# A change to a kernel

A Trainium2 kernel in Tile for eight cores. Each change is traced through the code before it is run; then its result is given, and at the end why.

## The inputs

From the reference program:

~~~python
D_MODEL = 2048
BATCH = 1
SEQ = 256
DEPTH = 1
GDN_HEADS = 8
GDN_DK = D_MODEL // 16
GDN_DV = D_MODEL // GDN_HEADS
GDN_QK = GDN_HEADS * GDN_DK
GDN_V = GDN_HEADS * GDN_DV
CONV_WIDTH = 4
RET_HEADS = 8
RET_DK = D_MODEL // 16
RET_DV = D_MODEL // RET_HEADS
RET_QK = RET_HEADS * RET_DK
RET_V = RET_HEADS * RET_DV
ROPE_BASE = 10000.0
CHUNK = 64
D_FF = ((8 * D_MODEL // 3 + 255) // 256) * 256
EPS = 1e-6
IN_SPLITS = (2 * GDN_QK + GDN_V, GDN_V, GDN_HEADS, GDN_HEADS,
             RET_QK, RET_QK, RET_V, RET_V, D_MODEL, D_MODEL)
N_IN = sum(IN_SPLITS)
kernel_name = "hybrid_gdn_retention_gated_merge"
_drawn_inputs = setup_float32
def setup_float32(seed: int = 0) -> dict:
    key = jax.random.key(0)
    ks = jax.random.split(key, 16)
    f32 = jnp.float32
    x = jax.random.normal(ks[0], (BATCH, SEQ, D_MODEL), f32)
    norm1_w = 1.0 + 0.02 * jax.random.normal(ks[1], (DEPTH, D_MODEL), f32)
    w_in = jax.random.normal(ks[2], (DEPTH, D_MODEL, N_IN), f32) * D_MODEL ** -0.5
    conv_w = jax.random.normal(ks[3], (DEPTH, CONV_WIDTH, 2 * GDN_QK + GDN_V), f32) * CONV_WIDTH ** -0.5
    a_log = jnp.log(jax.random.uniform(ks[4], (DEPTH, GDN_HEADS), f32, 1.0, 16.0))
    dt = jnp.exp(jax.random.uniform(ks[5], (DEPTH, GDN_HEADS), f32, float(np.log(1e-3)), float(np.log(1e-1))))
    dt_bias = dt + jnp.log(-jnp.expm1(-dt))
    gdn_norm_w = 1.0 + 0.02 * jax.random.normal(ks[6], (DEPTH, GDN_DV), f32)
    ret_norm_w = 1.0 + 0.02 * jax.random.normal(ks[7], (DEPTH, RET_V), f32)
    w_out = jax.random.normal(ks[8], (DEPTH, D_MODEL, D_MODEL), f32) * D_MODEL ** -0.5
    norm2_w = 1.0 + 0.02 * jax.random.normal(ks[9], (DEPTH, D_MODEL), f32)
    w_gate = jax.random.normal(ks[10], (DEPTH, D_MODEL, D_FF), f32) * D_MODEL ** -0.5
    w_up = jax.random.normal(ks[11], (DEPTH, D_MODEL, D_FF), f32) * D_MODEL ** -0.5
    w_down = jax.random.normal(ks[12], (DEPTH, D_FF, D_MODEL), f32) * D_FF ** -0.5
    norm_f_w = 1.0 + 0.02 * jax.random.normal(ks[13], (D_MODEL,), f32)
    return {"x": x, "norm1_w": norm1_w, "w_in": w_in, "conv_w": conv_w, "a_log": a_log,
            "dt_bias": dt_bias, "gdn_norm_w": gdn_norm_w, "ret_norm_w": ret_norm_w,
            "w_out": w_out, "norm2_w": norm2_w, "w_gate": w_gate, "w_up": w_up,
            "w_down": w_down, "norm_f_w": norm_f_w}
def setup_float32(seed=0):
    import zlib
    import numpy as np
    out = dict(_drawn_inputs(seed))
    spreads = {}
    factors = {'norm1_w': 3.097,
     'gdn_norm_w': 26.863,
     'ret_norm_w': 26.787,
     'norm2_w': 12.971,
     'norm_f_w': 7.703}
    for name, (base, spread) in spreads.items():
        noise = np.random.default_rng([zlib.crc32(name.encode()), seed]).standard_normal(out[name].shape)
        drawn = base * np.exp(spread * noise) if base else spread * noise
        out[name] = __import__('jax').numpy.asarray(drawn.astype(out[name].dtype))
    for name, factor in factors.items():
        out[name] = (out[name] * factor).astype(out[name].dtype)
    return out
def setup_inputs():
    return {k: jnp.asarray(v).astype(jnp.bfloat16) for k, v in setup_float32(0).items()}
~~~

## The kernel

This version passes the check below. Parts that the changes do not touch are left out, as marked.

~~~python
import heapq
from collections import deque
from contextlib import ExitStack, nullcontext
import numpy as np
import ml_dtypes
import concourse.bass as bass
import concourse.tile as tile
from concourse import mybir
BF = mybir.dt.bfloat16
F32 = mybir.dt.float32
A = mybir.AluOpType
AF = mybir.ActivationFunctionType
PE = mybir.EngineType.PE
CORES = ("core_a", "core_b", "hbm")
EPS = 1e-6
FLIGHT = 4
D = 2048
FF = 704
def input_shard_spec():
    col = (None, None, CORES)
    return {
        "w_out": col,
        "w_gate": col,
        "w_up": col,
        "w_down": col,
        "ret_norm_w": (None, CORES),
        "norm2_w": (None, CORES),
        "norm_f_w": (CORES,),
    }
# ... lines 30 to 32 left out
    lev = np.zeros((128, 128), np.float32)
# ... lines 34 to 37 left out
    small = np.concatenate([lev, lev.T], 1)
# ... lines 39 to 51 left out
class Pacer:
    def __init__(self):
        self.t = 0.0
        self.jobs = deque()
        self.due = []
        self.n = 0
    def at(self, delay, fn):
        self.n += 1
        heapq.heappush(self.due, (self.t + delay, self.n, fn))
    def _due(self):
        while self.due and self.due[0][0] <= self.t:
            heapq.heappop(self.due)[2]()
    def add(self, *jobs):
        self.jobs.extend(jobs)
    def step(self):
        self._due()
        while self.jobs:
            try:
                self.t += next(self.jobs[0])
                return True
            except StopIteration:
                self.jobs.popleft()
                self._due()
        return False
    def fill(self, ns):
        end = self.t + ns
        while self.t < end and self.step():
            pass
    def until(self, cond):
        while not cond():
            if not self.step():
                if cond() or not self.due:
                    break
                t, _, fn = heapq.heappop(self.due)
                self.t = max(self.t, t)
                fn()
def kernel(tc: tile.TileContext, ins: dict, outs: list) -> None:
# ... lines 89 to 96 left out
    V, S_, P_, T = nc.vector, nc.scalar, nc.gpsimd, nc.tensor
    pace = Pacer()
    with (
        tc.sbuf_pool(name="keep", bufs=1) as kp,
        tc.sbuf_pool(name="wpool", bufs=1) as wp,
        tc.sbuf_pool(name="work", bufs=1) as wk,
        tc.sbuf_pool(name="rot", bufs=2) as rt,
# ... lines 104 to 107 left out
    ):
        mixall = [kp.tile([128, 8, 256], BF, name=f"mixall{t}") for t in range(2)]
        hall = [kp.tile([128, 8, 256], BF, name=f"hall{t}") for t in range(2)]
        hss = [kp.tile([128, 8, 2], BF, name=f"hss{t}") for t in range(2)]
        wab = kp.tile([128, 8, 32], BF, name="wab")
        shared = mixall + hall + hss + [wab]
        with tc.collective(
            replica_groups=[list(range(8))], shared_outs=[s[:] for s in shared], sems=7
        ) as cc:
            def gather(idx, dst, src, cc=cc, ns=3000):
                inc = cc.remote_dma_broadcast_einops(
                    dst[:], src, remote_sem=cc.sems[idx], repeat="R p f -> S p R f"
                )
                cc.wait_inc(cc.sems[idx], inc, acquire=[dst[:]], expected_ns=ns)
            rows1 = wk.tile([16, 128], BF, name="rows1")
            ident_t = wk.tile([128, 128], BF, name="ident")
            V.memset(ident_t[:], 0.0)
            with tc.high_priority():
                P_.affine_select(
                    out=ident_t[:],
                    in_=ident_t[:],
# ... lines 129 to 134 left out
            ident = ident_t[:]
            xt = [wp.tile([128, D], BF, name=f"x{t}", offset=110592 + 4096 * t) for t in range(2)]
            sp_last = [None]
            def spq(dst, src):
                with tc.issue_after(sp_last[0].ins) if sp_last[0] else nullcontext():
                    sp_last[0] = nc.sync.dma_start(dst, src)
                return sp_last[0]
            def load_x(hf):
                for t in range(2):
                    (S_.dma_start if t > hf else spq)(
                        xt[t][:, hf * 1024 : (hf + 1) * 1024],
                        x[0, t * 128 : (t + 1) * 128, hf * 1024 : (hf + 1) * 1024],
                    )
            S_.dma_start(rows1[0:16, :], ins["norm1_w"][0, :].rearrange("(k c) -> k c", c=128))
            load_x(0)
            stream = []
            def bulk(dst, src, flight=4):
                d = spq(dst, src)
                if len(stream) >= flight:
                    tc.add_manual_dep(
# ... lines 155 to 162 left out
                return d
            pid = nc.partition_id()
            wc = wp.tile([128, 16, 768], BF, name="wc", offset=0)
            wt = wp.tile([128, 16, 1280], BF, name="wt", offset=24576)
            def load_in(dst, c0, off, n, ks=(0, 8), step=8):
                for k0 in ks:
                    bulk(
                        dst[:, k0 : k0 + step, c0 : c0 + n],
                        w_in[0, k0 * 128 : (k0 + step) * 128, bass.ds(off + pid * n, n)].rearrange(
                            "(k p) c -> p k c", p=128
                        ),
                    )
            load_in(wc, 256, 2048, 256, (0, 4), 4)
            wab_own = wk.tile([128, 2, 16], BF, name="wab_own")
            spq(
                wab_own[:],
                w_in[0, bass.ds(pid * 256, 256), 6144:6160].rearrange("(k p) c -> p k c", p=128),
            )
            alog_b = wk.tile([128, 2], BF, name="alog_b")
            P_.dma_start(alog_b[:, 1:2], ins["dt_bias"][0:1, bass.ds(pid, 1)].to_broadcast([128, 1]))
            P_.dma_start(alog_b[:, 0:1], ins["a_log"][0:1, bass.ds(pid, 1)].to_broadcast([128, 1]))
            gather(6, wab, wab_own[:].rearrange("p k c -> p (k c)"), ns=500)
            load_x(1)
            load_in(wc, 0, 1024, 128, (0, 4), 4)
            rows2 = wk.tile([4, 512], BF, name="rows2")
            for d0, c0, m in ((0, 1024, 128), (128, 0, 128), (256, 2048, 256)):
                P_.dma_start(rows2[:, d0 : d0 + m], ins["conv_w"][0, :, bass.ds(pid * m + c0, m)])
            load_in(wc, 0, 1024, 128, (8, 12), 4)
            small = wk.tile([128, 256], BF, name="small")
            spq(small[:], small_d[:, :])
            lev, levT = (small[:, 128 * i : 128 * i + 128] for i in range(2))
            load_in(wc, 256, 2048, 256, (8, 12), 4)
            load_in(wt, 0, 8208, 256)
            rotab = wk.tile([128, 769], BF, name="rotab")
# ... lines 197 to 199 left out
            load_in(wc, 640, 7184, 128)
            spq(rotab[:, 512:769], heads_d[bass.ds(pid, 1), :, :].rearrange("o p c -> p (o c)"))
            load_in(wt, 256, 4096, 256)
            gw = wk.tile([128, 256], BF, name="gw")
            rw = wk.tile([128, 256], BF, name="rw")
            rows3 = wk.tile([2, 128], BF, name="rows3")
            spq(gw[:], ins["gdn_norm_w"][0:1, :].to_broadcast([128, 256]))
            spq(rw[:], ins["ret_norm_w"][0:1, :].to_broadcast([128, 256]))
            spq(rows3[:], ins["norm2_w"][0, :].rearrange("(k c) -> k c", c=128))
            load_in(wt, 512, 12304, 256)
            load_in(wt, 768, 10256, 256)
            load_in(wt, 1024, 14352, 256)
            wo = wk.tile([128, 16, 256], BF, name="wo")
# ... lines 213 to 217 left out
            warm = wp.tile([128, 512], BF, name="warm", offset=118784)
            V.memset(warm[:], 0.0)
            warm_ps = pd.tile([128, 512], F32, name="dps")
            for _ in range(6):
                T.matmul(warm_ps[:], warm[:, 0:128], warm[:], start=True, stop=True)
            cst = wk.tile([128, 4], F32, name="cst")
            neghalf = cst[:, 0:2]
            P_.memset(neghalf, -0.5)
            P_.memset(cst[:, 2:3], 1.0)
            ones = wk.tile([128, 1], BF, name="ones")
            P_.memset(ones[:], 1.0)
            S_.preload_act_table_set("natural_log_exp_and_others")
            rk_i = [None]
            def rsqrt(out_, in_, n):
                rk_i[0] = P_.tensor_tensor(out_, in_, cst[:, 0:n], A.pow)
            cols1 = wk.tile([128, 16], F32, name="cols1")
            uT = wp.tile([128, 16, 256], BF, name="uT", offset=118784)
            st = wk.tile([128, 12], F32, name="st")
            ms, rs1, hr1 = st[:, 4:6], st[:, 6:8], st[:, 8:10]
            def xhalf(hf, t):
                half = xt[t][:, hf * 1024 : (hf + 1) * 1024]
                sq = wp.tile([128, 1024], BF, name=f"sq{hf}{t}", offset=65536 + 2048 * (2 * hf + t))
                acc = st[:, 2 * hf + t : 2 * hf + t + 1]
                ts = slice(t * 128, (t + 1) * 128)
                nv = 8 if hf else 5
                tp = pm.tile([128, nv, 128], BF, name="pmt")
                ta = pd.tile([128, 8 - nv, 128], BF, name="dps") if nv < 8 else None
                if hf + t == 0:
                    rows_ps = pm.tile([128, 16], BF, name="pmt")
                    T.transpose(rows_ps[:], rows1[0:16, :], ident[0:16, 0:16])
                    V.tensor_copy(cols1[:], rows_ps[:])
                for kk in range(8):
                    o_ = tp[:, kk, :] if kk < nv else ta[:, kk - nv, :]
                    T.transpose(o_, half[:, kk * 128 : (kk + 1) * 128], ident)
                ev = V.tensor_tensor(
                    uT[:, hf * 8 : hf * 8 + nv, ts],
                    tp[:],
                    cols1[:, hf * 8 : hf * 8 + nv].unsqueeze(2).to_broadcast([128, nv, 128]),
                    A.mult,
                )
                if hf == 0 and t:
                    with tc.issue_after(ev.ins):
                        V.tensor_tensor_reduce(sq[:], half, half, 1.0, 0.0, A.mult, A.add, acc)
                elif hf == 0:
                    S_.activation(sq[:], half, AF.Square, accum_out=acc)
                for kk in range(nv, 8):
                    k = hf * 8 + kk
                    last["ua"] = S_.activation(
                        uT[:, k, ts], ta[:, kk - nv, :], AF.Copy, scale=cols1[:, k : k + 1]
                    )
                if hf:
                    with tc.issue_after(last["ua"].ins):
                        last["sq"] = S_.activation(sq[:], half, AF.Square, accum_out=acc)
            last = {}
            xhalf(0, 0)
            xhalf(0, 1)
            def job_c(c0s, evacs):
                pss = [pd.tile([128, 256], F32, name="dps") for _ in c0s]
                for h4 in range(4):
                    for c0, ps in zip(c0s, pss):
                        for k in range(h4 * 4, h4 * 4 + 4):
                            T.matmul(
                                ps[:], wc[:, k, c0 : c0 + 128], uT[:, k, :], start=(k == 0), stop=(k == 15)
                            )
                            yield 131
                for ps, ev in zip(pss, evacs):
                    ev(ps)
            def job_t(t, c0, ev):
                ps = pd.tile([128, 256], F32, name="dps")
                for k in range(16):
                    T.matmul(
                        ps[:],
                        uT[:, k, t * 128 : (t + 1) * 128],
                        wt[:, k, c0 : c0 + 256],
                        start=(k == 0),
                        stop=(k == 15),
                    )
                    yield 131
                ev(ps)
            late = {}
            def ev_v(j):
                def f(ps):
                    late["v", j] = scaled(ps, last.get("X4", last["ksT"]) if j else last["kacc_i"])
                return f
            vjob = job_c([256, 384], [ev_v(0), ev_v(1)])
            for n, t in ((8, 0), (4, 1)):
                for _ in range(n):
                    next(vjob)
                xhalf(1, t)
            for _ in range(4):
                next(vjob)
            with tc.high_priority():
                V.tensor_tensor(ms, st[:, 0:2], st[:, 2:4], A.add)
                V.tensor_scalar(ms, ms, 1.0 / D, EPS, A.mult, A.add)
                rsqrt(rs1, ms, 2)
                V.tensor_scalar(hr1, rs1, 0.5, None, A.mult)
            def pair_of(src, n, name):
                hl = wk.tile([128, 2 * n], BF, name=name)
                V.tensor_copy(hl[:, 0:n], src)
                last["pair"] = V.tensor_tensor(hl[:, n : 2 * n], src, hl[:, 0:n], A.subtract)
                return hl
            def spread(ps, hl, n, c, rhs):
                for i in range(2):
                    col = hl[:, i * n + c : i * n + c + 1]
                    T.matmul(ps, col.to_broadcast([128, 128]), rhs, start=(i == 0), stop=(i == 1))
            with tc.high_priority():
                rs1_hl = pair_of(rs1, 2, "rs1hl")
            xo = wk.tile([128, 2, 256], BF, name="xo")
            for t in range(2):
                P_.tensor_copy(xo[:, t, :], xt[t][:, bass.ds(pid * 256, 256)])
            rrow = wk.tile([128, 256], F32, name="rrow")
            cols = wk.tile([128, 16], F32, name="cols")
            ksT = wk.tile([128, 256], BF, name="ksT")
            qsT = wk.tile([128, 256], BF, name="qsT")
            vsT = wk.tile([128, 2, 256], BF, name="vsT")
            def scaled(ps, after=None):
                pp = rt.tile([128, 256], F32, name="pp", bufs=3)
                with tc.high_priority(), tc.issue_after(after.ins) if after else nullcontext():
                    V.tensor_tensor(pp[:], ps[:], rrow[:], A.mult)
                return pp
            def conv(pp, r0, after=None):
                acc = rt.tile([128, 256], F32, name="cacc", bufs=3)
                w3 = cols[:, r0 + 3 : r0 + 4]
                if r0 and not after:
                    S_.activation(acc[:], pp[:], AF.Copy, scale=w3)
                else:
                    with tc.issue_after(after.ins) if after else nullcontext():
                        V.tensor_scalar(acc[:], pp[:], w3, None, A.mult)
                for j in range(1, 4):
                    w = cols[:, r0 + 3 - j : r0 + 4 - j]
                    with tc.issue_after(last["ghl"].ins) if j == 2 and not r0 else nullcontext():
                        i = V.scalar_tensor_tensor(
                            acc[:, j:256], pp[:, 0 : 256 - j], w, acc[:, j:256], A.mult, A.add
# ... lines 351 to 353 left out
                return acc
            def conv_silu(pp, r0, dst, after=None):
                acc = conv(pp, r0, after)
                with tc.issue_after(last["tab"].ins):
                    S_.activation(dst, acc[:], AF.Silu)
            def ev_k(ps):
                last["k_ps"] = ps
            def k_side(ps):
                rr_ps = pm.tile([128, 256], F32, name="pmt")
                for t in range(2):
                    spread(rr_ps[:, t * 128 : (t + 1) * 128], rs1_hl, 2, t, ident)
                with tc.high_priority():
                    last["rr"] = V.tensor_copy(rrow[:], rr_ps[:])
                    last["kpp"] = scaled(ps)
            def ev_q(ps):
                late["q"] = scaled(ps, last.get("X4"))
# ... lines 370 to 372 left out
            cv_ps = pm.tile([128, 16], BF, name="pmt")
# ... lines 374 to 377 left out
            ab_ps = pm.tile([128, 2, 16], F32, name="pmt")
            def ab_mm(t):
                for k in range(16):
                    T.matmul(
                        ab_ps[:, t, :],
                        uT[:, k, t * 128 : (t + 1) * 128],
                        wab[:, k // 2, (k % 2) * 16 : (k % 2 + 1) * 16],
                        start=(k == 0),
                        stop=(k == 15),
                    )
# ... lines 388 to 391 left out
            alog = wk.tile([128, 2], F32, name="alog")
            with tc.issue_after(last["sq"].ins):
                S_.copy(alog[:], alog_b[:])
            ab = wk.tile([128, 2, 2], F32, name="ab")
# ... lines 396 to 402 left out
            gs = wk.tile([128, 26], F32, name="gs")
# ... lines 404 to 423 left out
            th = wk.tile([128, 256], F32, name="th")
# ... lines 425 to 430 left out
            rot = [wk.tile([128, 256], BF, name=f"rot{s}") for s in range(2)]
            sc = wk.tile([128, 384], BF, name="sc")
            ready = set()
            pend = []
            def when(keys, fn):
                if all(k in ready for k in keys):
                    fn()
                else:
                    pend.append((keys, fn))
            at_t = {}
            def mark(key):
                ready.add(key)
                at_t[key] = pace.t
                for it in [p for p in pend if all(k in ready for k in p[0])]:
                    pend.remove(it)
                    it[1]()
            def ev_r(s):
                def f(ps):
                    raw = rt.tile([128, 256], BF, name="rraw", bufs=1)
                    hold = nullcontext() if s or "ZY" not in last else tc.issue_after(last["ZY"].ins)
                    with nullcontext() if s else tc.high_priority(), hold:
                        V.tensor_tensor(raw[:], ps[:], rrow[:], A.mult)
                    t1 = rt.tile([128, 256], BF, name="rt1", bufs=1)
                    P_.tensor_tensor(t1[:], raw[:], rotab[:, 0:256], A.mult)
                    t2 = rt.tile([128, 256], BF, name="rt2", bufs=2)
                    if s:
                        V.scalar_tensor_tensor(
                            t2[0:64, :], raw[64:128, :], -1.0, rotab[64:128, 256:512], A.mult, A.mult
                        )
                        V.tensor_tensor(t2[64:128, :], raw[0:64, :], rotab[0:64, 256:512], A.mult)
                        V.tensor_tensor(rot[s][:], t1[:], t2[:], A.add)
                    else:
                        P_.tensor_tensor(t2[0:64, :], raw[64:128, :], rotab[64:128, 256:512], A.mult)
                        P_.tensor_tensor(t2[64:128, :], raw[0:64, :], rotab[0:64, 256:512], A.mult)
                        P_.tensor_tensor(rot[s][0:64, :], t1[0:64, :], t2[0:64, :], A.subtract)
                        P_.tensor_tensor(rot[s][64:128, :], t1[64:128, :], t2[64:128, :], A.add)
                    ready.add(s)
                    if 0 in ready and 1 in ready:
                        pace.at(3900, scores)
                return f
            def scores():
                rq, rk_ = rot
                sc_ps = pm.tile([128, 384], F32, name="pmt")
                T.matmul(sc_ps[:, 0:256], rk_[:, 0:128], rq[:], start=True, stop=True)
                T.matmul(sc_ps[:, 256:384], rk_[:, 128:256], rq[:, 128:256], start=True, stop=True)
                V.tensor_tensor(sc[:, 0:256], sc_ps[:, 0:256], rotab[:, 512:768], A.mult)
                V.tensor_tensor(sc[:, 256:384], sc_ps[:, 256:384], rotab[:, 512:640], A.mult)
                ready.add("sc")
                for fn in waiting:
                    pace.at(2200, fn)
            waiting = []
            rv = [wk.tile([128, 256], BF, name=f"rv{t}") for t in range(2)]
            pb = [wk.tile([128, 256], BF, name=f"pb{t}") for t in range(2)]
            def ev_rv(t):
                def f(ps):
                    S_.activation(rv[t][:], ps[:], AF.Copy, scale=st[:, 6 + t : 7 + t])
                    if "sc" in ready:
                        pace.at(1500, lambda: ob(t))
                    elif t == 0:
                        waiting.append(lambda: ob(0))
                    else:
                        waiting.append(lambda: pace.at(5000, lambda: ob(1)))
                return f
            def ob(t):
                ob_ps = pm.tile([128, 256], F32, name="pmt")
# ... lines 496 to 500 left out
                with tc.high_priority() if t == 0 else nullcontext():
                    bst = rt.tile([128, 6], F32, name="bst")
                    V.bn_stats(bst[:], ob_ps[:])
                    mv = rt.tile([128, 4], F32, name="mv")
# ... lines 505 to 507 left out
                    obn = rt.tile([128, 256], BF, name="obn")
# ... lines 509 to 511 left out
            gt = [[wk.tile([128, 256], BF, name=f"gt{i}{t}") for i in range(4)] for t in range(2)]
            m1 = [wk.tile([128, 256], BF, name=f"m1{t}") for t in range(2)]
            def ev_g(t, i):
                def f(ps):
                    if i % 2 == 0:
                        S_.activation(gt[t][i][:], ps[:], AF.Silu, scale=st[:, 6 + t : 7 + t])
                    else:
                        S_.activation(gt[t][i][:], ps[:], AF.Tanh, scale=st[:, 8 + t : 9 + t])
                    if i == 1:
                        P_.tensor_tensor(m1[t][:], gt[t][0][:], gw[:], A.mult)
                        P_.tensor_tensor(gt[t][1][:], gt[t][1][:], m1[t][:], A.mult)
                        P_.tensor_tensor(m1[t][:], gt[t][1][:], m1[t][:], A.add)
                        mark(("m1", t))
                    if i == 3:
                        mx = rt.tile([128, 256], BF, name="mx")
                        def send():
                            mx_ps = pm.tile([128, 256], BF, name="pmt")
                            for j in range(2):
                                T.transpose(
                                    mx_ps[:, j * 128 : (j + 1) * 128], mx[:, j * 128 : (j + 1) * 128], ident
                                )
                            mxT = wk.tile([128, 256], BF, name=f"mxT{t}")
                            with tc.high_priority():
                                S_.copy(mxT[:], mx_ps[:])
                            gather(t, mixall[t], mxT[:])
                            pace.at((3400, 4500)[t], lambda: out_proj(t))
                        def mix():
                            with tc.high_priority():
                                V.scalar_tensor_tensor(
                                    gt[t][2][:], gt[t][3][:], 1.0, gt[t][2][:], A.add, A.mult
                                )
                                V.tensor_tensor(mx[:], gt[t][0][:], gt[t][2][:], A.add)
                            pace.at(max(at_t["ga", t] + 2300, at_t["pb", t] + 3100, pace.t + (1350, 1600)[t]) - pace.t, send)
                        when([("ga", t), ("sb", t)], mix)
                    if i == 2:
                        def gate_b():
                            with tc.high_priority() if t == 0 else nullcontext():
                                V.tensor_tensor(gt[t][2][:], gt[t][2][:], pb[t][:], A.mult)
                            mark(("sb", t))
                        when([("pb", t)], gate_b)
                return f
            h1 = [wk.tile([128, 2, 128], BF, name=f"h1_{t}") for t in range(2)]
            rs2 = [wk.tile([128, 128], F32, name=f"rs2_{t}") for t in range(2)]
            cols2 = wk.tile([128, 2], F32, name="cols2")
            xoT = wk.tile([128, 2, 256], BF, name="xoT")
            xc = wk.tile([128, 2, 256], F32, name="xc")
            def out_proj(t):
                ps = pd.tile([128, 2, 128], F32, name="dps")
# ... lines 560 to 569 left out
                hpay = wk.tile([128, 256], BF, name=f"hpay{t}")
                hsp = wk.tile([128, 2], BF, name=f"hsp{t}")
                for j in range(2):
# ... lines 573 to 579 left out
                    )
                gather(2 + t, hall[t], hpay[:])
                V.tensor_tensor(h1[t][:], ps[:], xoT[:, :, t * 128 : (t + 1) * 128], A.add)
                sq = rt.tile([128, 2, 128], BF, name="hsq")
                S_.activation(sq[:], h1[t][:], AF.Square)
                def send():
                    q_ps = pm.tile([128, 2], F32, name="pmt")
                    for j in range(2):
                        T.matmul(q_ps[:, j : j + 1], sq[:, j, :], ones[:], start=True, stop=True)
                    V.tensor_copy(hsp[:], q_ps[:])
                    gather(4 + t, hss[t], hsp[:])
                    ready.add(("hall", t))
                pace.at(1900, send)
            def rstd2(t):
                r2 = rt.tile([128, 4], F32, name="r2")
                V.reduce_sum(r2[:, 0:1], hss[t][:], axis=mybir.AxisListType.XY)
                V.tensor_scalar(r2[:, 1:2], r2[:, 0:1], 1.0 / D, EPS, A.mult, A.add)
                rsqrt(r2[:, 2:3], r2[:, 1:2], 1)
                hl = pair_of(r2[:, 2:3], 1, f"r2hl{t}")
                def f():
                    rp = pm.tile([128, 128], F32, name="pmt")
                    spread(rp[:], hl, 1, 0, ident)
                    V.tensor_copy(rs2[t][:], rp[:])
                return f
            pace.add(
                vjob,
                job_t(0, 0, ev_rv(0)),
                job_t(1, 0, ev_rv(1)),
                job_c([128], [ev_q]),
                job_c([512], [ev_r(0)]),
                job_c([640], [ev_r(1)]),
                job_t(0, 256, ev_g(0, 0)),
                job_t(0, 512, ev_g(0, 1)),
# ... lines 613 to 619 left out
            msl = wk.tile([128, 128], BF, name="msl")
            msl0 = wk.tile([128, 128], BF, name="msl0")
            muif = wk.tile([128, 128], BF, name="muif")
            P_.tensor_scalar(muif[:], levT, -1.0, None, A.is_ge)
            P_.tensor_scalar(msl[:], lev, 0.0, None, A.is_ge)
            P_.tensor_scalar(msl0[:], lev, 0.0, None, A.is_equal)
            mk = {l: wk.tile([128, 256], BF, name=f"mk{l}") for l in (1, 2, 3)}
            for l in mk:
                P_.tensor_scalar(mk[l][:], small[:, 0:256], float(l), None, A.is_equal)
            pace.fill(2900)
            g_ps = pm.tile([128, 258], F32, name="pmt")
            for t in range(2):
                spread(g_ps[:, t * 128 : (t + 1) * 128], g_hl, 2, t, muif[:])
            for i in range(2):
                T.matmul(
                    g_ps[:, 256:258], muif[:], g_hl[:, 2 * i : 2 * i + 2], start=(i == 0), stop=(i == 1)
                )
            gsb = wk.tile([128, 3], F32, name="gsb")
            dd = wp.tile([128, 256], F32, name="dd", offset=110592)
            lexp = wp.tile([128, 256], BF, name="lexp", offset=110592 + 2048)
            eg, ek = gs[:, 8:10], gs[:, 10:11]
            egrow = wk.tile([128, 128], BF, name="egrow")
            lm = wk.tile([128, 2, 128], BF, name="lm")
            lm0 = wk.tile([128, 2, 128], BF, name="lm0")
            lmT = wk.tile([128, 2, 128], BF, name="lmT")
            with tc.high_priority(), tc.issue_after(tab1.ins):
                V.tensor_scalar(gsb[:, 0:2], g_ps[:, 256:258], -1.0, None, A.mult)
                V.tensor_copy(gsb[:, 2:3], g_ps[:, 127:128])
                for t in range(2):
# ... lines 649 to 660 left out
                V.tensor_tensor(
                    lm0[:],
                    lexp[:].rearrange("p (t c) -> p t c", t=2),
                    msl0[:].unsqueeze(1).to_broadcast([128, 2, 128]),
                    A.mult,
                )
            with ExitStack() as es:
                for i in exps + [last["tanh_k"]]:
                    es.enter_context(tc.issue_after(i.ins))
                last["tab"] = S_.preload_act_table_set("silu_and_others")
            ss_ps = pm.tile([128, 2], F32, name="pmt")
            pace.fill(1500)
            kk_ps = pm.tile([128, 2, 128], F32, name="pmt")
            for t in range(2):
                ts = slice(t * 128, (t + 1) * 128)
                T.matmul(kk_ps[:, t, :], ksT[:, ts], ksT[:, ts], start=True, stop=True)
            with tc.high_priority():
                sqk = rt.tile([128, 256], BF, name="sqk")
# ... lines 679 to 684 left out
            attT = wk.tile([128, 2, 128], BF, name="attT")
            qgB = wk.tile([128, 128], BF, name="qgB")
            qe = wk.tile([128, 2], F32, name="qe")
            def lm_side():
                lt_ps = pm.tile([128, 2, 128], BF, name="pmt")
                for t in range(2):
                    T.transpose(lt_ps[:, t, :], lm[:, t, :], ident)
                V.tensor_tensor(lmT[:], lt_ps[:], ident.unsqueeze(1).to_broadcast([128, 2, 128]), A.add)
            def q_side():
                qk_ps = pm.tile([128, 2, 128], F32, name="pmt")
# ... lines 695 to 699 left out
                sqq = rt.tile([128, 256], BF, name="sqk")
                P_.tensor_tensor(sqq[:], qsT[:], qsT[:], A.mult)
                def norm():
                    qs_ps = pm.tile([128, 2], F32, name="pmt")
                    for t in range(2):
                        T.matmul(
                            qs_ps[:, t : t + 1], sqq[:, t * 128 : (t + 1) * 128], ones[:], start=True, stop=True
                        )
                    V.tensor_scalar(qe[:], qs_ps[:], EPS, 4.0 * 128.0 * EPS, A.add, A.mult)
# ... lines 709 to 711 left out
            with tc.high_priority():
# ... lines 713 to 715 left out
                an = wk.tile([128, 2, 128], BF, name="an")
                P = wk.tile([128, 2, 128], BF, name="P")
# ... lines 718 to 733 left out
            wfb = wk.tile([128, 256], BF, name="wfb")
# ... lines 735 to 743 left out
            pt_ps = pm.tile([128, 2, 128], BF, name="pmt")
            for t in range(2):
                T.transpose(pt_ps[:, t, :], P[:, t, :], ident)
            PT = wk.tile([128, 2, 128], BF, name="PT")
# ... lines 748 to 750 left out
            ant = wk.tile([128, 2, 128], BF, name="ant")
            def ant_side():
                ant_ps = pm.tile([128, 2, 128], BF, name="pmt")
                for t in range(2):
                    T.transpose(ant_ps[:, t, :], an[:, t, :], ident)
                with tc.high_priority():
                    S_.copy(ant[:], ant_ps[:])
                for l in range(1, 4):
                    level(l, False)
                    level(l, True)
                cl[4] = an
            pace.at(1750, ant_side)
            def level(l, tr):
                c = wp.tile(
# ... lines 765 to 777 left out
            def mm2(ps, o, lhs, rhs):
                for t in range(2):
                    T.matmul(ps[:, o + t, :], lhs[:, t, :], rhs[:, t, :], start=True, stop=True)
                pace.t += 130
            def pair():
                return (
                    pg.tile([128, 4, 128], F32, name="gX"),
                    pg.tile([128, 4, 128], F32, name="gY"),
                )
            kSc = wk.tile([128, 128], BF, name="kSc")
            bv = [wk.tile([128, 256], BF, name=f"bv{t}") for t in range(2)]
            def v_side(t):
                v_ps = pm.tile([128, 256], BF, name="pmt")
                for j in range(2):
                    T.transpose(
                        v_ps[:, j * 128 : (j + 1) * 128], vsT[:, j, t * 128 : (t + 1) * 128], ident
                    )
                S_.activation(bv[t][:], v_ps[:], AF.Copy, scale=br[:, t : t + 1])
                if t:
                    return
                kt_ps = pm.tile([128, 128], BF, name="pmt")
                T.transpose(kt_ps[:], ksT[:, 0:128], ident)
                S_.activation(kSc[:], kt_ps[:], AF.Copy, scale=ek)
            def conv_q():
                conv_silu(late["q"], 4, qsT[:])
                pace.at(3500, q_side)
            def conv_v(j):
                conv_silu(late["v", j], 8 + 4 * j, vsT[:, j, :], None if j else last["an"])
                if j:
                    pace.at(3700, lambda: v_side(0))
                    pace.at(5200, lambda: v_side(1))
# ... lines 809 to 813 left out
            with tc.high_priority():
                P2 = wk.tile([128, 2, 128], BF, name="P2")
                P2T = wk.tile([128, 2, 128], BF, name="P2T")
                V.tensor_copy(P2[:], gx[:, 0:2, :])
                S_.copy(P2T[:], gy[:, 0:2, :])
                X = rt.tile([128, 2, 128], BF, name="X")
                Y = rt.tile([128, 2, 128], BF, name="Y")
# ... lines 821 to 829 left out
            with tc.high_priority():
                P4 = wk.tile([128, 2, 128], BF, name="P4")
                P4T = wk.tile([128, 2, 128], BF, name="P4T")
                X2 = rt.tile([128, 2, 128], BF, name="X")
                Y2 = rt.tile([128, 2, 128], BF, name="Y")
# ... lines 835 to 839 left out
                X, Y = X2, Y2
            pace.fill(1300)
            with tc.high_priority():
# ... lines 843 to 845 left out
                X2 = rt.tile([128, 2, 128], BF, name="X")
                Y2 = rt.tile([128, 2, 128], BF, name="Y")
                V.tensor_tensor(Y2[:], gy[:, 0:2, :], Y[:], A.add)
                V.tensor_tensor(X2[:], gx[:, 0:2, :], X[:], A.add)
                X, Y = X2, Y2
            for l in range(1, 5):
# ... lines 852 to 854 left out
                with tc.high_priority():
                    gx, gy = pair()
                    ZY = rt.tile([128, 2, 128], BF, name="ZY")
                    mm2(gy, 0, cl[l], Y)
                    last["ZY"] = V.tensor_copy(ZY[:], gy[:, 0:2, :])
                    ZX = rt.tile([128, 2, 128], BF, name="ZX")
# ... lines 861 to 863 left out
                with tc.high_priority():
                    gx, gy = pair()
                    mm2(gy, 0, X, ZY)
                    Y2 = rt.tile([128, 2, 128], BF, name="Y")
                    V.tensor_tensor(Y2[:], gy[:, 0:2, :], Y[:], A.add)
                    mm2(gx, 0, Y, ZX)
                    X2 = rt.tile([128, 2, 128], BF, name="X")
                    V.tensor_tensor(X2[:], gx[:, 0:2, :], X[:], A.add)
                    X, Y = X2, Y2
                convs[l - 1]()
            with tc.high_priority():
                gx, gy = pair()
                ZY = rt.tile([64, 2, 64], BF, name="Z4", bufs=1)
# ... lines 877 to 892 left out
            u_ps = pm.tile([128, 256], F32, name="pmt")
            T.matmul(u_ps[:], Y[:, 0, :], bv[0][:], start=True, stop=True)
            uA = wk.tile([128, 256], BF, name="uA")
            with tc.high_priority():
                S_.copy(uA[:], u_ps[:])
            ra = wk.tile([128, 4], F32, name="ra")
            def oa_post(t, o_ps):
                junk = rt.tile([128, 256], BF, name="junk", bufs=1)
# ... lines 901 to 904 left out
                def gate():
                    with tc.high_priority(), tc.issue_after(last["rB"].ins):
                        V.scalar_tensor_tensor(
                            gt[t][0][:], o_ps, ra[:, 2 + t : 3 + t], m1[t][:], A.mult, A.mult
                        )
                    mark(("ga", t))
# ... lines 911 to 914 left out
            s_ps = pm.tile([128, 256], F32, name="pmt")
            T.matmul(s_ps[:], kSc[:], uA[:], start=True, stop=True)
            oa_post(0, o_pss[0])
            St = wk.tile([128, 256], BF, name="S")
# ... lines 919 to 921 left out
            ks_ps = pm.tile([128, 256], F32, name="pmt")
            T.matmul(ks_ps[:], ksT[:, 128:256], St[:], start=True, stop=True)
            rB = wk.tile([128, 256], BF, name="rB")
# ... lines 925 to 929 left out
            ub_ps = pm.tile([128, 256], F32, name="pmt")
            T.matmul(ub_ps[:], Y[:, 1, :], rB[:], start=True, stop=True)
            uB = wk.tile([128, 256], BF, name="uB")
# ... lines 933 to 938 left out
            wgu = wp.tile([128, 16, 2, FF], BF, name="wgu", offset=65536)
            w5 = wp.tile([128, 16, 128], BF, name="w5", offset=110592)
# ... lines 941 to 949 left out
            wd = wp.tile([128, 8, 5, 256], BF, name="wd", offset=0)
            wdp = wp.tile([128, 4, 256], BF, name="wdp", offset=20480)
            def load_wd():
                wdv = ins["w_down"][0].rearrange("(r f) c -> r f c", r=8)
                for r in range(8):
                    bulk(wd[:, r, 0:3, :], wdv[r, 0:384, :].rearrange("(m p) c -> p m c", p=128), 10)
                    bulk(wd[:, r, 3:5, :], wdv[r, 448:704, :].rearrange("(m p) c -> p m c", p=128), 10)
                wdo = wdv[:, 384:448, :].rearrange("(j two) f c -> two f j c", two=2)
                for o in range(2):
                    bulk(wdp[64 * o : 64 * o + 64, :, :], wdo[o], 10)
                bulk(wfb[:], ins["norm_f_w"][:].rearrange("(o c) -> o c", o=1).to_broadcast([128, 256]), 4)
            def own_cols():
                xo_ps = pm.tile([128, 2, 256], BF, name="pmt")
# ... lines 963 to 968 left out
                c2_ps = pm.tile([128, 2], BF, name="pmt")
# ... lines 970 to 976 left out
            apay = [wp.tile([128, 6, 128], BF, name=f"apay{t}", offset=118784 + 1536 * t) for t in range(2)]
            fpt = [wp.tile([128, 256], BF, name=f"fp{t}", offset=121856 + 512 * t) for t in range(2)]
            half = wk.tile([128, 1], F32, name="half")
            with tc.issue_after(last["eps", 0].ins):
                V.tensor_copy(half[:], rotab[:, 768:769])
            def job_pair(t, m0, m1):
                jobs = [job_gu(t, m0), job_gu(t, m1)]
                for n in (16, 12, 4):
                    for j in jobs:
                        for _ in range(n):
                            yield next(j)
                for j in jobs:
                    for c in j:
                        yield c
            def job_gu(t, m):
                n = 2 if m < 5 else 1
                ps = pd.tile([128, n, 128], F32, name="dps")
# ... lines 994 to 1004 left out
                def ev():
                    rsb = rs2[t][:].unsqueeze(1).to_broadcast([128, n, 128])
                    gu = rt.tile([128, n, 128], BF, name=f"gu{n}")
                    V.tensor_tensor(gu[:], ps[:], rsb, A.mult)
                    sg = rt.tile([128, 128], BF, name="sg")
# ... lines 1010 to 1017 left out
                    else:
                        u2 = rt.tile([128, 128], BF, name="u2", bufs=1)
# ... lines 1020 to 1031 left out
                def ev0():
                    rs_mm[t]()
                    ev()
                    mark(("rs", t))
# ... lines 1036 to 1048 left out
        aall = [wp.tile([128, 2, 8, 384], BF, name=f"aall{t}", offset=24576 + 12288 * t) for t in range(2)]
        fall = [wp.tile([128, 8, 256], BF, name=f"fall{t}", offset=49152 + 4096 * t) for t in range(2)]
        fsa = [wk.tile([128, 8, 2], F32, name=f"fsa{t}") for t in range(2)]
        with tc.collective(
            replica_groups=[list(range(8))], shared_outs=[s[:] for s in aall + fall + fsa], sems=10
        ) as cc2:
            def gather_a(i):
                t, h = divmod(i, 2)
                dst = aall[t][:, h]
                inc = cc2.remote_dma_broadcast_einops(
                    dst,
                    apay[t][:, 3 * h : 3 * h + 3, :].rearrange("p m t -> p (m t)"),
                    remote_sem=cc2.sems[i],
                    repeat="R p f -> S p R f",
                )
                cc2.wait_inc(cc2.sems[i], inc, acquire=[dst], expected_ns=4000)
# ... lines 1065 to 1072 left out
            epsc = wk.tile([128, 1], F32, name="epsc")
# ... lines 1074 to 1076 left out
            fss = [wk.tile([128, 2], F32, name=f"fs{t}") for t in range(2)]
            rf = [wk.tile([128, 3], F32, name=f"rf{t}") for t in range(2)]
            def gather_s(t):
                inc = cc2.remote_dma_broadcast_einops(
                    fsa[t][:], fss[t][:], remote_sem=cc2.sems[8 + t], repeat="R p f -> S p R f"
                )
                cc2.wait_inc(cc2.sems[8 + t], inc, acquire=[fsa[t][:]], expected_ns=2000)
            cut = (0, 192, 256)
            def gather_y(t, j):
                dst = fall[t][:, :, cut[j] : cut[j + 1]]
                inc = cc2.remote_dma_broadcast_einops(
                    dst,
                    fpt[t][:, cut[j] : cut[j + 1]],
                    remote_sem=cc2.sems[4 + 2 * t + j],
                    repeat="R p f -> S p R f",
                )
                cc2.wait_inc(cc2.sems[4 + 2 * t + j], inc, acquire=[dst], expected_ns=3000)
            def down(t):
                am = wp.tile([128, 4, 128], BF, name=f"am{t}", offset=123008 + 1024 * t)
                ao = aall[t][:, 1, :, 256:384].rearrange("p (j two) f -> p j two f", two=2)
                V.tensor_tensor(am[:], ao[:, :, 0, :], ao[:, :, 1, :], A.add)
                def half_y(j):
                    cs = slice(cut[j], cut[j + 1])
                    y = pd.tile([128, cut[j + 1] - cut[j]], F32, name="dps")
# ... lines 1101 to 1125 left out
                    js = rt.tile([128, 256], BF, name="junk", bufs=1)
# ... lines 1127 to 1132 left out
            def final(t):
                fs = rf[t]
                V.reduce_sum(fs[:, 0:1], fsa[t][:], axis=mybir.AxisListType.XY)
                S_.activation(fs[:, 1:2], fs[:, 0:1], AF.Sqrt, scale=1.0 / D, bias=epsc[:])
                V.reciprocal(fs[:, 2:3], fs[:, 1:2])
                fin = wp.tile([128, 8, 256], BF, name=f"fin{t}", offset=110592 + 4096 * t)
                ov = out[0, t * 128 : (t + 1) * 128, :].rearrange("p (r c) -> p r c", r=8)
                for q, lo, hi in ((nc.sync, 0, 2), (S_, 2, 4), (nc.sync, 4, 8)):
                    V.tensor_scalar(fin[:, lo:hi, :], fall[t][:, lo:hi, :], fs[:, 2:3], None, A.mult)
                    q.dma_start(ov[:, lo:hi, :], fin[:, lo:hi, :])
# ... lines 1143 to 1154 left out
~~~

## The check

Each version is built for the chip and then run in the instruction-level simulator with its race detector on. The run must end, and the outputs must be finite and agree with the reference within bounds. A version can fail by a data race, a semaphore race, a deadlock, NaN or inf, wrong values, a read of memory that it has not written, or a refusal by the build. The simulator fills memory that was never written with NaN and refuses most reads of bytes that still belong to an earlier tile. Tile gives a tile its slot at its first write; tiles of one tag take their slots in the order in which the code first writes them, while other ready work may be reordered; a deadlock over slots is found when the kernel is built.

## Change 1, to the kernel above

~~~diff
--- before.py
+++ after.py
@@ -121,7 +121,12 @@
                 cc.wait_inc(cc.sems[idx], inc, acquire=[dst[:]], expected_ns=ns)
             rows1 = wk.tile([16, 128], BF, name="rows1")
             ident_t = wk.tile([128, 128], BF, name="ident")
+            warm = wp.tile([128, 512], BF, name="warm", offset=118784)
+            V.memset(warm[:], 0.0)
             V.memset(ident_t[:], 0.0)
+            cst = wk.tile([128, 4], F32, name="cst")
+            neghalf = cst[:, 0:2]
+            ones = wk.tile([128, 1], BF, name="ones")
             with tc.high_priority():
                 P_.affine_select(
                     out=ident_t[:],
@@ -132,6 +137,9 @@
                     pattern=[[-1, 128]],
                     channel_multiplier=1,
                 )
+                P_.memset(neghalf, -0.5)
+                P_.memset(cst[:, 2:3], 1.0)
+                P_.memset(ones[:], 1.0)
             ident = ident_t[:]
             xt = [wp.tile([128, D], BF, name=f"x{t}", offset=110592 + 4096 * t) for t in range(2)]
             sp_last = [None]
@@ -181,12 +189,13 @@
             alog_b = wk.tile([128, 2], BF, name="alog_b")
             P_.dma_start(alog_b[:, 1:2], ins["dt_bias"][0:1, bass.ds(pid, 1)].to_broadcast([128, 1]))
             P_.dma_start(alog_b[:, 0:1], ins["a_log"][0:1, bass.ds(pid, 1)].to_broadcast([128, 1]))
-            gather(6, wab, wab_own[:].rearrange("p k c -> p (k c)"), ns=500)
             load_x(1)
             load_in(wc, 0, 1024, 128, (0, 4), 4)
             rows2 = wk.tile([4, 512], BF, name="rows2")
             for d0, c0, m in ((0, 1024, 128), (128, 0, 128), (256, 2048, 256)):
-                P_.dma_start(rows2[:, d0 : d0 + m], ins["conv_w"][0, :, bass.ds(pid * m + c0, m)])
+                rows2_i = P_.dma_start(rows2[:, d0 : d0 + m], ins["conv_w"][0, :, bass.ds(pid * m + c0, m)])
+            with tc.issue_after(rows2_i.ins):
+                gather(6, wab, wab_own[:].rearrange("p k c -> p (k c)"), ns=500)
             load_in(wc, 0, 1024, 128, (8, 12), 4)
             small = wk.tile([128, 256], BF, name="small")
             spq(small[:], small_d[:, :])
@@ -215,17 +224,9 @@
                     wo[:, k0 : k0 + 8, :],
                     ins["w_out"][0, k0 * 128 : (k0 + 8) * 128, :].rearrange("(k p) c -> p k c", p=128),
                 )
-            warm = wp.tile([128, 512], BF, name="warm", offset=118784)
-            V.memset(warm[:], 0.0)
             warm_ps = pd.tile([128, 512], F32, name="dps")
             for _ in range(6):
                 T.matmul(warm_ps[:], warm[:, 0:128], warm[:], start=True, stop=True)
-            cst = wk.tile([128, 4], F32, name="cst")
-            neghalf = cst[:, 0:2]
-            P_.memset(neghalf, -0.5)
-            P_.memset(cst[:, 2:3], 1.0)
-            ones = wk.tile([128, 1], BF, name="ones")
-            P_.memset(ones[:], 1.0)
             S_.preload_act_table_set("natural_log_exp_and_others")
             rk_i = [None]
             def rsqrt(out_, in_, n):
@@ -249,12 +250,13 @@
                 for kk in range(8):
                     o_ = tp[:, kk, :] if kk < nv else ta[:, kk - nv, :]
                     T.transpose(o_, half[:, kk * 128 : (kk + 1) * 128], ident)
-                ev = V.tensor_tensor(
-                    uT[:, hf * 8 : hf * 8 + nv, ts],
-                    tp[:],
-                    cols1[:, hf * 8 : hf * 8 + nv].unsqueeze(2).to_broadcast([128, nv, 128]),
-                    A.mult,
-                )
+                for a, b in ((0, 2), (2, nv)) if nv < 8 else ((0, nv),):
+                    ev = V.tensor_tensor(
+                        uT[:, hf * 8 + a : hf * 8 + b, ts],
+                        tp[:, a:b, :],
+                        cols1[:, hf * 8 + a : hf * 8 + b].unsqueeze(2).to_broadcast([128, b - a, 128]),
+                        A.mult,
+                    )
                 if hf == 0 and t:
                     with tc.issue_after(ev.ins):
                         V.tensor_tensor_reduce(sq[:], half, half, 1.0, 0.0, A.mult, A.add, acc)
@@ -271,11 +273,11 @@
             last = {}
             xhalf(0, 0)
             xhalf(0, 1)
-            def job_c(c0s, evacs):
+            def job_c(c0s, evacs, groups=(0, 4, 8, 12, 16)):
                 pss = [pd.tile([128, 256], F32, name="dps") for _ in c0s]
-                for h4 in range(4):
+                for ka, kb in zip(groups, groups[1:]):
                     for c0, ps in zip(c0s, pss):
-                        for k in range(h4 * 4, h4 * 4 + 4):
+                        for k in range(ka, kb):
                             T.matmul(
                                 ps[:], wc[:, k, c0 : c0 + 128], uT[:, k, :], start=(k == 0), stop=(k == 15)
                             )
@@ -299,13 +301,11 @@
                 def f(ps):
                     late["v", j] = scaled(ps, last.get("X4", last["ksT"]) if j else last["kacc_i"])
                 return f
-            vjob = job_c([256, 384], [ev_v(0), ev_v(1)])
-            for n, t in ((8, 0), (4, 1)):
+            vjob = job_c([256, 384], [ev_v(0), ev_v(1)], (0, 2, 5, 8, 12, 16))
+            for n, t in ((10, 0), (6, 1)):
                 for _ in range(n):
                     next(vjob)
                 xhalf(1, t)
-            for _ in range(4):
-                next(vjob)
             with tc.high_priority():
                 V.tensor_tensor(ms, st[:, 0:2], st[:, 2:4], A.add)
                 V.tensor_scalar(ms, ms, 1.0 / D, EPS, A.mult, A.add)
@@ -620,12 +620,15 @@
             msl = wk.tile([128, 128], BF, name="msl")
             msl0 = wk.tile([128, 128], BF, name="msl0")
             muif = wk.tile([128, 128], BF, name="muif")
-            P_.tensor_scalar(muif[:], levT, -1.0, None, A.is_ge)
-            P_.tensor_scalar(msl[:], lev, 0.0, None, A.is_ge)
-            P_.tensor_scalar(msl0[:], lev, 0.0, None, A.is_equal)
+            with tc.issue_after(rk_i[0].ins):
+                mask_i = P_.tensor_scalar(muif[:], levT, -1.0, None, A.is_ge)
+            with tc.issue_after(mask_i.ins):
+                P_.tensor_scalar(msl0[:], lev, 0.0, None, A.is_equal)
+                P_.tensor_scalar(msl[:], lev, 0.0, None, A.is_ge)
             mk = {l: wk.tile([128, 256], BF, name=f"mk{l}") for l in (1, 2, 3)}
             for l in mk:
-                P_.tensor_scalar(mk[l][:], small[:, 0:256], float(l), None, A.is_equal)
+                with tc.issue_after(mask_i.ins):
+                    P_.tensor_scalar(mk[l][:], small[:, 0:256], float(l), None, A.is_equal)
             pace.fill(2900)
             g_ps = pm.tile([128, 258], F32, name="pmt")
             for t in range(2):
~~~

### Trace

1. Hunks in order.
 - (a) `warm` (wp, offset 118784, [128,512] BF), its memset, and the tiles `cst` and `ones` are created before the identity is built.
 - (b) The three `P_.memset` on `cst` and `ones` move into the high-priority block behind `P_.affine_select`.
 - (c) `gather(6, wab, ...)` moves behind the `rows2` loads, inside `tc.issue_after(rows2_i.ins)`; it uses semaphore 6.
 - (d) The old places of `warm`, `cst` and `ones` are deleted; the six warm matmuls stay.
 - (e) In `xhalf`, the VectorE evacuation of `tp` into `uT` is split at 2 when `nv` is 5.
 - (f) `job_c` takes `groups`, default `(0, 4, 8, 12, 16)`.
 - (g) `vjob` uses `(0, 2, 5, 8, 12, 16)`; the hand-run trips become 10 and 6 instead of 8, 4 and 4.
 - (h) The mask instructions on GpSimd get `issue_after` edges, and `msl0` is computed before `msl`.

2. Hunk (a), addresses. `warm` holds 512 × 2 = 1024 bytes, 118784 to 119808. `xt[0]` covers 110592 to 114688 and `xt[1]` covers 114688 to 118784. Does the earlier `warm` now meet the x loads that follow it? It does not: `xt[1]` ends at the byte where `warm` begins. `sq` at 65536 and up, `wc` (0 to 24576) and `wt` (24576 to 65536) are clear as well.

3. `uT` starts at 118784 too, with 16·256·2 = 8192 bytes, so it covers `warm`. Its first write is in `xhalf(0, 0)`, traced after `T.matmul(warm_ps[:], warm[:, 0:128], warm[:], ...)`. Tile releases `warm` after its last accessor, and that release depends on the matmuls, so the `uT` write waits for it. The matmuls need only the memset and one `dps` slot, neither of which depends on `uT`. No circular wait arises.

4. Hunk (b), contents. `neghalf = cst[:, 0:2]` is set to -0.5 and `cst[:, 2:3]` to 1.0. `rsqrt` reads `cst[:, 0:n]` with n of 2 or 1 in the printed calls, so both columns are written under the same tile. `ones[:]` is wholly written, and its printed readers (`T.matmul(..., ones[:], ...)`) come much later in the trace. Each memset is GpSimd on SBUF, which is legal. Neighbours on that engine are the affine select on `ident_t` and the later DMA starts; none touches those bytes. The affine select still follows `V.memset(ident_t[:], 0.0)`, a cross-engine dependency that Tile tracks.

5. Hunk (c): does `gather` still follow its producer? `wab_own` is filled by `spq` before the new place, so the broadcast's read is ordered behind that DMA by its tracked dependency. `wab` is read by `ab_mm`, traced later than the gather, and `cc.wait_inc(cc.sems[idx], inc, acquire=[dst[:]], ...)` sits inside the same function, so the wait travels with the send. Semaphore 6 serves only this call: the other printed calls use `t`, `2 + t` and `4 + t`, giving 0 to 5. `sems=7` still fits.

6. Could the added edge close a cycle? `rows2_i` is the last of three GpSimd DMAs into `rows2`, bound on every trip of a three-trip loop. Those loads read `conv_w` and wait for nothing from `wab`. An edge to an already traced instruction on the same engine points backward only. All eight cores run the same order, so each sends after its own `rows2` starts, with no dependence on a peer's send. The edge is NoSync and need not carry data, since the data dependency runs through `wab_own`. Closed.

7. Hunk (e), shapes. The conditional expression covers both tuples: for `nv` 5 the pairs are (0,2) and (2,5); for 8 the single pair is (0,8). With hf 0, the output `uT[:, 0:2, ts]`, input `tp[:, 0:2, :]` and scale `cols1[:, 0:2]` are all [128,2,128]; then 2:5 gives [128,3,128]. With hf 1, `uT[:, 8:16, ts]` is one piece as before. Columns 5 to 7 stay with ScalarE from `ta`. All 16 columns are written.

8. Does the first piece read `tp` while TensorE still writes slices 2 to 4 in the same bank? `tp` is 5·128·2 = 1280 bytes, one bank, and the Trainium skill's PSUM page warns that a TensorE write and a VectorE read of one bank and quadrant at once is an error. All eight transposes are traced before the first evacuation, and Tile serializes same-bank pairs of two engines within a tensor. The read waits for the five writes into `tp`. ScalarE reads `ta`, another tile and bank. Closed.

9. Operand rules: each new `V.tensor_tensor` has one PSUM input (`tp`) and one SBUF input (`cols1`), within the one-PSUM-input limit on the PSUM page. The output is SBUF. After the loop `ev` is the second piece, so `issue_after(ev.ins)` follows both in trace order on VectorE.

10. Hunks (f) and (g), counts. Groups for `vjob`: k 0..1 for both columns makes 4 yields; k 2..4 adds 6, total 10; k 5..7 adds 6, total 16; 8..11 adds 8; 12..15 adds 8, total 32. The first ten `next` calls therefore run k 0 to 4, and six more run k 5 to 7. All read `uT[:, k, :]` with k < 8, written by `xhalf(0, 0)` and `xhalf(0, 1)`. k = 8 is first met inside the pacer, after both `xhalf(1, t)` calls. Previously 8+4+4 = 16 also ran by hand, so 16 remain for the pacer and its clock sees the same time.

11. Accumulation: each `ps` gets k 0 to 15 once, with `start` at 0 and `stop` at 15. Are interleaved groups a hazard to the written-bits? Each `ps` is [128,256] F32, padded to its own bank, so one start cannot clear the other's bits. First writes under tag `dps` run `warm_ps`, `ta` of (0,0), `ta` of (0,1), then the two `vjob` tiles; the second is merely written two matmuls sooner. The hf 1 calls take only `pmt`, in unchanged order, and their evacuation reads nothing that `vjob` writes. No slot deadlock follows. Calls without `groups` keep the old partition.

12. Hunk (h): `rk_i[0]` is set by `rsqrt(rs1, ms, 2)` well before, hence not None, and is a GpSimd instruction. Does that instruction need a mask? Its chain is `st`, `ms`, `cst`; no. `mask_i` writes `muif`, and the others hang behind it on the same engine. `msl`, `msl0`, `muif` and each `mk{l}` are distinct tiles with distinct names, fully written from `small`. The printed users, `spread(g_ps..., muif[:])`, the `T.matmul(g_ps[:, 256:258], muif[:], ...)` and the `msl0` product, come after. Lines 649 to 660 are left out but also lie later. Swapping `msl` and `msl0` has no shared bytes.

13. Weighing. Every moved write still precedes its first read in trace order; counts, shapes and banks agree; added edges point backward. The riskiest new access is the split evacuation of `tp` in the bank TensorE has just filled, closed by all the `T.transpose(o_, ...)` preceding it in one tile. Next is the moved gather, closed by its own `cc.wait_inc`. The forecast is a pass, with leftover doubt in how `issue_after` treats the collective's helper instructions.

Verdict before the run: it passes the check (chance of passing: 90 in 100).

### Result

The version passed the check.

## Why change 1 passed

A near version read memory that it had not written, or went out of bounds:

~~~text
concourse.bass_interp.WorkerFailure: Worker process crashed during simulation: 1 (exit code 1), 2 (exit code 1), 3 (exit code 1), 5 (exit code 1), 6 (exit code 1), 7 (exit code 1), 8 (exit code 1)
Worker 1 raised RuntimeError: Attempt to read data for sbuf tensor cst_132 (id: 16) accessed memory that's uninitialized
(The other workers' errors are in this exception's `raised`, and on stderr.)
~~~

From that version to this one:

~~~diff
--- before.py
+++ after.py
@@ -139,4 +139,5 @@
                 )
                 P_.memset(neghalf, -0.5)
+                P_.memset(cst[:, 2:3], 1.0)
                 P_.memset(ones[:], 1.0)
             ident = ident_t[:]
~~~

The easiest place to break was the move of the `cst` and `ones` setup. The change deletes the old block holding `P_.memset(neghalf, -0.5)`, `P_.memset(cst[:, 2:3], 1.0)` and `P_.memset(ones[:], 1.0)`, so every column that the block wrote must be written again at the new place. `cst` is `[128, 4]`; `neghalf` covers only columns 0 and 1, and column 2 has a memset of its own. All three memsets stand again behind `P_.affine_select`, so columns 0 to 2 and all of `ones` are written before any reader.

The near version differs by one line, `P_.memset(cst[:, 2:3], 1.0)`. Without it the simulator stopped with "Attempt to read data for sbuf tensor cst_132" that was "uninitialized". Both printed `rsqrt` calls read `cst[:, 0:2]` or `cst[:, 0:1]`, which `neghalf` covers, and the line that mends the fault writes column 2 alone, so the failing read takes in column 2 and stands in a left-out line. The message names the tensor, not the reader.

The deciding rule comes from the check and the message: a version can fail by a read of bytes that nothing wrote. Tile orders a read behind a write that precedes it in trace order; it supplies no missing write.

On a chip. No chip run of this version is shown, and a pass in the simulator leaves that open.

The trace in hindsight. The forecast was right. Step 4 decided it: it lists both writes to `cst` and the one to `ones`. It names readers only for columns 0 and 1 and for `ones`; the reader of column 2 is in left-out lines, so it did not show what the memset of column 2 serves.

Recounted: `warm` ends at 119808, `uT` holds 8192 bytes, `tp` holds 1280 bytes, and the `vjob` groups yield 4, 6, 6, 8 and 8, in all 32, of which 16 run by hand.

The pass settles, for the simulator, the doubt in step 13 about `issue_after` around the collective.

To carry over. When a change moves the memsets of a constant tile, list the columns each one writes and check that every column still read, in left-out code too, has its write at the new place.
